# mLSTM pair in layer 1: chunk-state layout, inter-chunk scan, value matmuls and output normalisation

A Trainium2 kernel in Tile, reviewed for correctness before it was run.

## The reference

~~~python
import jax
import jax.numpy as jnp
from jax import lax
import numpy as np
D_MODEL = 1024
BATCH = 1
SEQ = 512
DEPTH = 2
GRID_W = 64
CTX_LEN = 256
D_FF = 4 * D_MODEL
D_MIX = D_MODEL
CHUNK = 64
Q_BLOCK = 128
EPS = 1e-6
ROPE_THETA = 10000.0
GLA_H = 8
GLA_DK = D_MIX // (4 * GLA_H)
GLA_DV = D_MIX // (2 * GLA_H)
GLA_LR = 16
GLA_TAU = 16.0
ATT_H = 8
ATT_KV = 2
ATT_HD = D_MIX // (2 * ATT_H)
ML_H = 8
ML_HD = D_MIX // (2 * ML_H)
ML_D = ML_H * ML_HD
CONV_W = 3
RET_H = 8
RET_HD = D_MIX // (2 * RET_H)
RET_D = RET_H * RET_HD
AB_SIZES = (GLA_H * GLA_DK, GLA_H * GLA_DK, GLA_H * GLA_DV, GLA_H * GLA_DV, GLA_LR, GLA_LR, ATT_H * ATT_HD, ATT_KV * ATT_HD, ATT_KV * ATT_HD)
AB_IN = sum(AB_SIZES)
CD_SIZES = (ML_D, ML_D, RET_D, RET_D, RET_D, RET_D)
CD_IN = sum(CD_SIZES)
N_EVEN = (DEPTH + 1) // 2
N_ODD = DEPTH // 2
kernel_name = 'hybrid_gla_gqa_mlstm_retention_dit'
def rmsnorm(x, g):
    xf = x.astype(jnp.float32)
    y = xf * lax.rsqrt(jnp.mean(xf * xf, axis=-1, keepdims=True) + EPS)
    return (y * g.astype(jnp.float32)).astype(x.dtype)
def modulate(x, g, shift, scale):
    return rmsnorm(x, g) * (1.0 + scale) + shift
def sq_relu_mlp(h, w1, w2):
    return jnp.square(jax.nn.relu(h @ w1)) @ w2
def heads(t, n_heads):
    b, l, _ = t.shape
    return t.reshape(b, l, n_heads, -1).transpose(0, 2, 1, 3)
def merge(t):
    b, h, l, d = t.shape
    return t.transpose(0, 2, 1, 3).reshape(b, l, h * d)
def split_cols(u, sizes):
    return jnp.split(u, np.cumsum(sizes)[:-1].tolist(), axis=-1)
def flip_seq(t):
    return jnp.flip(t, axis=2)
def grid_angles(n_tokens, head_dim):
    n_rows = n_tokens // GRID_W
    rows, cols = jnp.meshgrid(jnp.arange(n_rows), jnp.arange(GRID_W), indexing='ij')
    axis_dim = head_dim // 2
    inv_freq = ROPE_THETA ** (-jnp.arange(0, axis_dim, 2, dtype=jnp.float32) / axis_dim)
    ang_r = rows.reshape(-1, 1).astype(jnp.float32) * inv_freq
    ang_c = cols.reshape(-1, 1).astype(jnp.float32) * inv_freq
    return ang_r, ang_c
def rope_axis(x, ang):
    x1, x2 = jnp.split(x, 2, axis=-1)
    cos, sin = jnp.cos(ang), jnp.sin(ang)
    return jnp.concatenate([x1 * cos - x2 * sin, x1 * sin + x2 * cos], axis=-1)
def axial_rope(x, ang_r, ang_c):
    xf = x.astype(jnp.float32)
    half = x.shape[-1] // 2
    y = jnp.concatenate([rope_axis(xf[..., :half], ang_r), rope_axis(xf[..., half:], ang_c)], axis=-1)
    return y.astype(x.dtype)
def short_conv(x, w, b):
    y = lax.conv_general_dilated(x, w[:, None, :], window_strides=(1,), padding=[(CONV_W // 2, CONV_W // 2)],
                                 dimension_numbers=('NWC', 'WIO', 'NWC'), feature_group_count=x.shape[-1])
    return y + b
def gla_dir(q, k, v, log_g, state0, want_out):
    bsz, nh, length, dk = q.shape
    dv = v.shape[-1]
    n = length // CHUNK
    q, k, v, lg = (t.reshape(bsz, nh, n, CHUNK, t.shape[-1]) for t in (q, k, v, log_g))
    b = jnp.cumsum(lg.astype(jnp.float32), axis=3)
    b_end = b[:, :, :, -1:, :]
    u = jnp.einsum('bhncd,bhnce->bhnde', k * jnp.exp(b_end - b), v)
    decay = jnp.exp(b_end[:, :, :, 0, :])
    def step(s, inp):
        dec, uc = inp
        return dec[..., None] * s + uc, s
    s_final, s_start = lax.scan(step, state0, (jnp.moveaxis(decay, 2, 0), jnp.moveaxis(u, 2, 0)))
    if not want_out:
        return None, s_final
    s_start = jnp.moveaxis(s_start, 0, 2)
    qd = q * jnp.exp(b)
    ki = k * jnp.exp(-b)
    tril = jnp.tril(jnp.ones((CHUNK, CHUNK), dtype=bool))
    a = jnp.where(tril, jnp.einsum('bhnid,bhnjd->bhnij', qd, ki), 0.0)
    o = jnp.einsum('bhnij,bhnje->bhnie', a, v) + jnp.einsum('bhnid,bhnde->bhnie', qd, s_start)
    return o.reshape(bsz, nh, length, dv).astype(v.dtype), s_final
def mlstm_dir(q, k, v, i_pre, logf, state0, want_out):
    bsz, nh, length, d = q.shape
    n = length // CHUNK
    q, k, v = (t.reshape(bsz, nh, n, CHUNK, d) for t in (q, k, v))
    ig = i_pre.reshape(bsz, nh, n, CHUNK).astype(jnp.float32)
    b = jnp.cumsum(logf.reshape(bsz, nh, n, CHUNK).astype(jnp.float32), axis=-1)
    b_end = b[..., -1]
    a = b_end[..., None] - b + ig
    m_loc = jnp.max(a, axis=-1)
    w = jnp.exp(a - m_loc[..., None])
    u_c = jnp.einsum('bhnc,bhncd,bhnce->bhnde', w, k, v)
    u_n = jnp.einsum('bhnc,bhncd->bhnd', w, k)
    def step(carry, inp):
        c_s, n_s, m_s = carry
        be, ml, uc, un = inp
        m_new = jnp.maximum(be + m_s, ml)
        s_old = jnp.exp(be + m_s - m_new)
        s_new = jnp.exp(ml - m_new)
        new = (s_old[..., None, None] * c_s + s_new[..., None, None] * uc,
               s_old[..., None] * n_s + s_new[..., None] * un, m_new)
        return new, carry
    final, starts = lax.scan(step, state0, tuple(jnp.moveaxis(t, 2, 0) for t in (b_end, m_loc, u_c, u_n)))
    if not want_out:
        return None, final
    c_st, n_st, m_st = (jnp.moveaxis(t, 0, 2) for t in starts)
    tril = jnp.tril(jnp.ones((CHUNK, CHUNK), dtype=bool))
    dmat = jnp.where(tril, b[..., :, None] - b[..., None, :] + ig[..., None, :], -jnp.inf)
    m_inter = b + m_st[..., None]
    m_i = jnp.maximum(m_inter, jnp.max(dmat, axis=-1))
    qk = jnp.einsum('bhnid,bhnjd->bhnij', q, k) * jnp.exp(dmat - m_i[..., None])
    s_inter = jnp.exp(m_inter - m_i)
    num = jnp.einsum('bhnij,bhnje->bhnie', qk, v) + s_inter[..., None] * jnp.einsum('bhnid,bhnde->bhnie', q, c_st)
    den = jnp.sum(qk, axis=-1) + s_inter * jnp.einsum('bhnid,bhnd->bhni', q, n_st)
    h = num / jnp.maximum(jnp.abs(den), jnp.exp(-m_i))[..., None]
    return h.reshape(bsz, nh, length, d).astype(v.dtype), final
def bidir_two_stream(scan_dir, lat_fwd, lat_bwd, ctx_fwd, ctx_bwd, state0, ctx_out):
    ctx_of, st_f = scan_dir(*ctx_fwd, state0, ctx_out)
    lat_of, _ = scan_dir(*lat_fwd, st_f, True)
    ctx_ob, st_b = scan_dir(*[flip_seq(t) for t in ctx_bwd], state0, ctx_out)
    lat_ob, _ = scan_dir(*[flip_seq(t) for t in lat_bwd], st_b, True)
    lat = lat_of + flip_seq(lat_ob)
    ctx = ctx_of + flip_seq(ctx_ob) if ctx_out else None
    return lat, ctx
def softmax_attend(q, k, v):
    s = jnp.einsum('bkgqd,bksd->bkgqs', q, k).astype(jnp.float32) * (q.shape[-1] ** -0.5)
    p = jax.nn.softmax(s, axis=-1).astype(v.dtype)
    return jnp.einsum('bkgqs,bksd->bkgqd', p, v)
def blocked_attend(q, k, v):
    bsz, nkv, g, length, d = q.shape
    nb = length // Q_BLOCK
    qb = jnp.moveaxis(q.reshape(bsz, nkv, g, nb, Q_BLOCK, d), 3, 0)
    ob = lax.map(lambda blk: softmax_attend(blk, k, v), qb)
    return jnp.moveaxis(ob, 0, 3).reshape(bsz, nkv, g, length, d)
def group_q(q):
    b, h, l, d = q.shape
    return q.reshape(b, ATT_KV, h // ATT_KV, l, d)
def mix_ab(ul, uc, w_gate, b_gate, gla_g, qk_g, ctx_out):
    lat, cx = split_cols(ul, AB_SIZES), split_cols(uc, AB_SIZES)
    n_lat = ul.shape[1]
    def gla_streams(p):
        q = heads(p[0], GLA_H) * GLA_DK ** -0.5
        k, v = heads(p[1], GLA_H), heads(p[2], GLA_H)
        lg_f, lg_b = (heads(jax.nn.log_sigmoid((lr @ w_gate[d] + b_gate[d]).astype(jnp.float32)) / GLA_TAU, GLA_H)
                      for d, lr in enumerate((p[4], p[5])))
        return (q, k, v, lg_f), (q, k, v, lg_b)
    lat_f, lat_b = gla_streams(lat)
    ctx_f, ctx_b = gla_streams(cx)
    s0 = jnp.zeros((ul.shape[0], GLA_H, GLA_DK, GLA_DV), jnp.float32)
    o_lat, o_ctx = bidir_two_stream(gla_dir, lat_f, lat_b, ctx_f, ctx_b, s0, ctx_out)
    def gla_out(o, g):
        return merge(rmsnorm(o, gla_g)) * jax.nn.silu(g)
    ang_r, ang_c = grid_angles(n_lat, ATT_HD)
    def q_of(p):
        return rmsnorm(heads(p[6], ATT_H), qk_g[0])
    def kv_of(p):
        return rmsnorm(heads(p[7], ATT_KV), qk_g[1]), heads(p[8], ATT_KV)
    k_l, v_l = kv_of(lat)
    k_c, v_c = kv_of(cx)
    q_l = axial_rope(q_of(lat), ang_r, ang_c)
    k_l = axial_rope(k_l, ang_r, ang_c)
    k_all = jnp.concatenate([k_c, k_l], axis=2)
    v_all = jnp.concatenate([v_c, v_l], axis=2)
    att_l = merge(blocked_attend(group_q(q_l), k_all, v_all).reshape(q_l.shape))
    y_lat = jnp.concatenate([gla_out(o_lat, lat[3]), att_l], axis=-1)
    if not ctx_out:
        return y_lat, None
    q_c = q_of(cx)
    att_c = merge(softmax_attend(group_q(q_c), k_c, v_c).reshape(q_c.shape))
    return y_lat, jnp.concatenate([gla_out(o_ctx, cx[3]), att_c], axis=-1)
def mix_cd(ul, uc, conv_w, conv_b, w_qkv, w_gate, b_gate, ml_g, skip, decay_logit, ret_g, ctx_out):
    lat, cx = split_cols(ul, CD_SIZES), split_cols(uc, CD_SIZES)
    bsz, n_lat = ul.shape[0], ul.shape[1]
    def ml_streams(p):
        xc = jax.nn.silu(short_conv(p[0], conv_w, conv_b))
        xch = heads(xc, ML_H)
        q = jnp.einsum('bhld,hde->bhle', xch, w_qkv[0])
        k = jnp.einsum('bhld,hde->bhle', xch, w_qkv[1])
        v = jnp.einsum('bhld,hde->bhle', heads(p[0], ML_H), w_qkv[2])
        gin = jnp.concatenate([merge(q), merge(k), merge(v)], axis=-1)
        dirs = []
        for d in range(2):
            z = jnp.swapaxes((gin @ w_gate[d] + b_gate[d]).astype(jnp.float32), 1, 2)
            dirs.append((q * ML_HD ** -0.5, k, v, z[:, :ML_H], jax.nn.log_sigmoid(z[:, ML_H:])))
        return xc, dirs[0], dirs[1]
    xc_l, lat_f, lat_b = ml_streams(lat)
    xc_c, ctx_f, ctx_b = ml_streams(cx)
    s0 = (jnp.zeros((bsz, ML_H, ML_HD, ML_HD), jnp.float32), jnp.zeros((bsz, ML_H, ML_HD), jnp.float32),
          jnp.zeros((bsz, ML_H), jnp.float32))
    h_lat, h_ctx = bidir_two_stream(mlstm_dir, lat_f, lat_b, ctx_f, ctx_b, s0, ctx_out)
    def ml_out(h, xc, z):
        return (merge(rmsnorm(h, ml_g)) + skip * xc) * jax.nn.silu(z)
    ang_r, ang_c = grid_angles(n_lat, RET_HD)
    log_decay = jax.nn.log_sigmoid(decay_logit.astype(jnp.float32))
    def ret_streams(p, rotate):
        q, k, v = heads(p[2], RET_H), heads(p[3], RET_H), heads(p[4], RET_H)
        if rotate:
            q, k = axial_rope(q, ang_r, ang_c), axial_rope(k, ang_r, ang_c)
        q = q * RET_HD ** -0.5
        lg = [jnp.broadcast_to(log_decay[d][None, :, None, None], k.shape) for d in range(2)]
        return (q, k, v, lg[0]), (q, k, v, lg[1])
    rl_f, rl_b = ret_streams(lat, True)
    rc_f, rc_b = ret_streams(cx, False)
    s0r = jnp.zeros((bsz, RET_H, RET_HD, RET_HD), jnp.float32)
    r_lat, r_ctx = bidir_two_stream(gla_dir, rl_f, rl_b, rc_f, rc_b, s0r, ctx_out)
    def ret_out(o, g):
        return merge(rmsnorm(o, ret_g)) * jax.nn.silu(g)
    y_lat = jnp.concatenate([ml_out(h_lat, xc_l, lat[1]), ret_out(r_lat, lat[5])], axis=-1)
    if not ctx_out:
        return y_lat, None
    return y_lat, jnp.concatenate([ml_out(h_ctx, xc_c, cx[1]), ret_out(r_ctx, cx[5])], axis=-1)
def setup_inputs(seed: int = 0) -> dict:
    key = jax.random.key(seed)
    ks = iter(jax.random.split(key, 32))
    def nrm(shape, s):
        return jax.random.normal(next(ks), shape, jnp.float32) * s
    f_bias = jnp.linspace(3.0, 6.0, ML_H, dtype=jnp.float32)
    ret_logit = jnp.log(2.0 ** (5.0 + jnp.arange(RET_H, dtype=jnp.float32)) - 1.0)
    return {
        'x': nrm((BATCH, SEQ, D_MODEL), 1.0),
        'c': nrm((BATCH, D_MODEL), 1.0),
        'ctx': nrm((BATCH, CTX_LEN, D_MODEL), 1.0),
        'c_ctx': nrm((D_MODEL,), 1.0),
        'ada_w': nrm((DEPTH, D_MODEL, 6 * D_MODEL), D_MODEL ** -0.5),
        'ada_b': nrm((DEPTH, 6 * D_MODEL), 0.02),
        'norm_g': 1.0 + nrm((DEPTH, 4, D_MODEL), 0.05),
        'w_out': nrm((DEPTH, D_MIX, D_MODEL), D_MIX ** -0.5),
        'mlp_w1': nrm((DEPTH, D_MODEL, D_FF), D_MODEL ** -0.5),
        'mlp_w2': nrm((DEPTH, D_FF, D_MODEL), D_FF ** -0.5),
        'ab_w_in': nrm((N_EVEN, D_MODEL, AB_IN), D_MODEL ** -0.5),
        'gla_w_gate': nrm((N_EVEN, 2, GLA_LR, GLA_H * GLA_DK), GLA_LR ** -0.5),
        'gla_b_gate': nrm((N_EVEN, 2, GLA_H * GLA_DK), 0.02),
        'gla_norm_g': 1.0 + nrm((N_EVEN, GLA_DV), 0.05),
        'att_qk_norm_g': 1.0 + nrm((N_EVEN, 2, ATT_HD), 0.05),
        'cd_w_in': nrm((N_ODD, D_MODEL, CD_IN), D_MODEL ** -0.5),
        'ml_conv_w': nrm((N_ODD, CONV_W, ML_D), CONV_W ** -0.5),
        'ml_conv_b': nrm((N_ODD, ML_D), 0.02),
        'ml_w_qkv': nrm((N_ODD, 3, ML_H, ML_HD, ML_HD), ML_HD ** -0.5),
        'ml_w_gate': nrm((N_ODD, 2, 3 * ML_D, 2 * ML_H), (3 * ML_D) ** -0.5),
        'ml_b_gate': jnp.concatenate([nrm((N_ODD, 2, ML_H), 0.1), f_bias + nrm((N_ODD, 2, ML_H), 0.1)], axis=-1),
        'ml_norm_g': 1.0 + nrm((N_ODD, ML_HD), 0.05),
        'ml_skip': 1.0 + nrm((N_ODD, ML_D), 0.05),
        'ret_decay_logit': ret_logit + nrm((N_ODD, 2, RET_H), 0.1),
        'ret_norm_g': 1.0 + nrm((N_ODD, RET_HD), 0.05),
    }
def reference(x, c, ctx, c_ctx, ada_w, ada_b, norm_g, w_out, mlp_w1, mlp_w2, ab_w_in, gla_w_gate, gla_b_gate,
              gla_norm_g, att_qk_norm_g, cd_w_in, ml_conv_w, ml_conv_b, ml_w_qkv, ml_w_gate, ml_b_gate, ml_norm_g,
              ml_skip, ret_decay_logit, ret_norm_g):
    lat, cx = x, ctx
    for layer in range(DEPTH):
        ctx_out = layer < DEPTH - 1
        g = norm_g[layer]
        mod_l = jnp.split((jax.nn.silu(c) @ ada_w[layer] + ada_b[layer])[:, None, :], 6, axis=-1)
        mod_c = jnp.split(jax.nn.silu(c_ctx) @ ada_w[layer] + ada_b[layer], 6, axis=-1)
        ul = modulate(lat, g[0], mod_l[0], mod_l[1])
        uc = modulate(cx, g[0], mod_c[0], mod_c[1])
        j = layer // 2
        if layer % 2 == 0:
            yl, yc = mix_ab(ul @ ab_w_in[j], uc @ ab_w_in[j], gla_w_gate[j], gla_b_gate[j], gla_norm_g[j],
                            att_qk_norm_g[j], ctx_out)
        else:
            yl, yc = mix_cd(ul @ cd_w_in[j], uc @ cd_w_in[j], ml_conv_w[j], ml_conv_b[j], ml_w_qkv[j],
                            ml_w_gate[j], ml_b_gate[j], ml_norm_g[j], ml_skip[j], ret_decay_logit[j],
                            ret_norm_g[j], ctx_out)
        lat = lat + mod_l[2] * rmsnorm(yl @ w_out[layer], g[1])
        lat = lat + mod_l[5] * rmsnorm(sq_relu_mlp(modulate(lat, g[2], mod_l[3], mod_l[4]), mlp_w1[layer], mlp_w2[layer]), g[3])
        if ctx_out:
            cx = cx + mod_c[2] * rmsnorm(yc @ w_out[layer], g[1])
            cx = cx + mod_c[5] * rmsnorm(sq_relu_mlp(modulate(cx, g[2], mod_c[3], mod_c[4]), mlp_w1[layer], mlp_w2[layer]), g[3])
    return lat
_drawn_inputs = setup_inputs
def setup_inputs(seed=0):
    import zlib
    import numpy as np
    out = dict(_drawn_inputs(seed))
    spreads = {}
    factors = {'gla_b_gate': 7.603,
     'att_qk_norm_g': 8.0,
     'ml_conv_b': 3.916,
     'ml_norm_g': 30.167,
     'ml_skip': 31.104,
     'ret_norm_g': 23.725,
     'gla_norm_g': 3.093}
    for name, (base, spread) in spreads.items():
        noise = np.random.default_rng([zlib.crc32(name.encode()), seed]).standard_normal(out[name].shape)
        drawn = base * np.exp(spread * noise) if base else spread * noise
        out[name] = jnp.asarray(drawn.astype(out[name].dtype))
    for name, factor in factors.items():
        out[name] = (out[name] * factor).astype(out[name].dtype)
    return out
~~~

## The kernel before

This version passed the check below.

Parts that the change does not touch are left out, as marked.

~~~python
from contextlib import ExitStack, contextmanager
import numpy as np
import concourse.bass as bass
import concourse.tile as tile
from concourse import mybir
F32 = mybir.dt.float32
F32R = mybir.dt.float32r
I32 = mybir.dt.int32
AF = mybir.ActivationFunctionType
ALU = mybir.AluOpType
AX = mybir.AxisListType
PSUM = bass.MemoryType.PSUM
DRAM = bass.MemoryType.DRAM
D = 1024
NT = 6
TOK = 768
NCTX = 256
DFF = 4096
EPS = 1e-6
def _consts():
    f = np.float32
    p = np.arange(128)
# ... lines 23 to 95 left out
_P_CONST = ["ident", "asel"]
_L0_CONST = ["trif", "trib", "sxf", "sxb", "indf", "indb", "diag2", "upper", "greset", "wgm"]
_ROPE = ["cos", "sin"]
# ... lines 99 to 101 left out
_CORDER = _P_CONST + _L0_CONST + _ROPE + ["rsel"] + _L1M_CONST + _L1S_CONST + _L1R_CONST
# ... lines 103 to 112 left out
PLAN = {
# ... lines 114 to 120 left out
class Kern:
# ... lines 122 to 125 left out
    def T(self, pool, shape, dt=F32, tag=None, bufs=None):
# ... lines 127 to 131 left out
        return pool.tile(shape, dt, name=nm, tag=tag or nm, **kw)
    @contextmanager
    def pool(self, name, side=None, space=None, bufs=1):
# ... lines 135 to 139 left out
        with self.tc.tile_pool(**kw) as p:
# ... lines 141 to 151 left out
    def pm(self):
        return self.T(self.ps, [128, 512], F32, tag="M", bufs=1)
    def po(self):
        return self.T(self.ps, [128, 512], F32, tag="O", bufs=1)
    def pmo(self):
# ... lines 157 to 203 left out
    def ada_steps(self, layer, parts, ps):
        nc = self.nc
        W = self.a["ada_w"][layer]
# ... lines 207 to 243 left out
    def ada_part(self, layer, part, pool):
        nc = self.nc
        W = self.a["ada_w"][layer]
# ... lines 247 to 273 left out
    def startup(self, uT):
        nc = self.nc
        W = self.a["ada_w"][0]
# ... lines 277 to 343 left out
    def prep(self, xt, gs, sh, un, uT, col):
# ... lines 345 to 349 left out
        for b in range(2):
            h = slice(b * 512, (b + 1) * 512)
            nc.vector.scalar_tensor_tensor(out=un[:, h], in0=un[:, h], scalar=r, in1=sh[:, h], op0=ALU.mult, op1=ALU.add)
            pt = self.pb()
# ... lines 354 to 363 left out
    def post_halves(self, ss, xt, yg, out=None):
# ... lines 365 to 367 left out
        for m in range(2):
            h = slice(m * 512, (m + 1) * 512)
            nc.vector.scalar_tensor_tensor(out=xt[:, h], in0=yg[:, h], scalar=r, in1=xt[:, h], op0=ALU.mult, op1=ALU.add)
            nc.sync.dma_start(out=out[:, h], in_=xt[:, h])
# ... lines 372 to 391 left out
    def mm3(self, out, st, mv, start, stop):
        mm = self.nc.tensor.matmul
        mm(out, st[0], mv[0], start=start, stop=False)
        mm(out, st[0], mv[1], start=False, stop=False)
        mm(out, st[1], mv[0], start=False, stop=stop)
    def proj_tok(self, *args, **kw):
        for _ in self.proj_steps(*args, **kw):
            pass
    def proj_steps(self, W, segs, uT, tiles, evac, both=False, w=None):
        n = sum(w for _, w in segs)
        w = w or self.w_cols(W, segs)
# ... lines 403 to 432 left out
    def w_out_unit(self, layer, k, xw=None, into=None):
        nc, W = self.nc, self.a["w_out"][layer]
        def dm(raw):
            if layer == 0 and k >= 4:
                nc.sync.dma_start(out=raw[0:64, :], in_=W[512 + (k - 4) * 64:576 + (k - 4) * 64, :])
                nc.sync.dma_start(out=raw[64:128, :], in_=W[768 + (k - 4) * 64:832 + (k - 4) * 64, :])
# ... lines 439 to 443 left out
    def out_proj(self, layer, ws, yT, src, dst, uT, rest, xw, tiles, tc0, shared=0):
        nc = self.nc
        W = self.a["w_out"][layer]
# ... lines 447 to 475 left out
    def mlp(self, layer, uT, n, hp, hpool, yacc, xw, spans, done, side=iter(())):
# ... lines 477 to 484 left out
        def matmuls(w1, ps, s0, s1):
            for k in range(8):
                st = [w1[i][:, k * 128:(k + 1) * 128] for i in range(2)]
                mv = [uT[i][k // 4][:, k % 4, s0:s1] for i in range(2)]
                for p, c0, c1 in ps:
                    if c0 <= s0 and s1 <= c1:
                        self.mm3(p[:, s0 - c0:s1 - c0], st, mv, k == 0, k == 7)
        def wide():
# ... lines 493 to 509 left out
        def hidden(b):
            hT = [self.big(r, F32R, n) for r in hp]
            w2, f = [], 0
            if b == 0:
                f = 3 if n > 512 else 4
                w1 = [load1(x) for x in range(3)] + [load1(x, self.w1, ("wh", "wl")) for x in range(3, f)]
                o, m = [(self.po(), 0, 512)], (self.pm(), 512 if n > 512 else 0, n)
                ps = [o + [m], wide(), wide()] if n > 512 else [o, wide(), wide(), [m]]
                for s in spans[0]:
# ... lines 519 to 532 left out
        def second(b, hT, w2):
            for t in range(nt):
                y = yacc(t)
                ss = self.T(self.cst, [128, 2], F32, tag="ss2", bufs=4) if b == 7 else None
                for m in range(2):
                    ps = self.pmo()
                    for f in range(4):
                        st = [hT[i][:, f, t * 128:(t + 1) * 128] for i in range(2)]
                        mv = [w2[f][i][:, m * 512:(m + 1) * 512] for i in range(2)]
                        self.mm3(ps, st, mv, f == 0, f == 3)
                    if m == 0 and t in PLAN["side"]:
                        next(side, None)
                    dst = y[:, m * 512:(m + 1) * 512]
# ... lines 546 to 563 left out
    def gla(self, ga, gqk, gv, lr, done):
# ... lines 565 to 592 left out
        nc.scalar.copy(lrT, pt[:, :768])
        Xs = [(self.T(ga, [128, 768]), self.T(ga, [128, 256])) for _ in range(2)]
        for X, XC in Xs:
            nc.gpsimd.memset(X, 0.0)
            nc.gpsimd.memset(XC, 0.0)
        for p in range(4):
# ... lines 599 to 620 left out
            E = expo(pc, 1.0, "E")
# ... lines 622 to 644 left out
            nc.vector.tensor_tensor(out=dec, in0=dec, in1=C["greset"], op=ALU.mult)
            D0 = self.T(ga, [128, 768], F32, tag="t1", bufs=2)
            nc.scalar.copy(D0[:, :704].rearrange("p (e s) -> p e s", s=11), dec.unsqueeze(1).to_broadcast([128, 64, 11]))
            pu = self.pa()
            for c in range(12):
# ... lines 650 to 657 left out
            U = self.T(ga, [128, 768], F32, tag="Ei", bufs=1)
# ... lines 659 to 662 left out
            for h in range(2):
                X, XC = Xs[h]
                for d in range(2):
                    r = slice(64 * h + 32 * d, 64 * h + 32 * d + 32)
                    xc = XC[r].rearrange("p (e c) -> p e c", c=4)
                    if d == 0:
                        nc.vector.tensor_tensor_scan(out=X[r, 0:704], data0=D0[r, :704], data1=U[r, :704], initial=0.0, op0=ALU.mult, op1=ALU.add)
                        nc.gpsimd.tensor_copy(xc[:, :, 1:4], X[r, 0:704].rearrange("p (e s) -> p e s", s=11)[:, :, 0:3])
                    else:
                        nc.vector.tensor_tensor_scan(out=X[r, 3:707][:, ::-1], data0=D0[r, :704][:, ::-1], data1=U[r, :704][:, ::-1],
                                                     initial=0.0, op0=ALU.mult, op1=ALU.add)
                        nc.gpsimd.tensor_copy(xc[:, :, 0:3], X[r, 3:707].rearrange("p (e s) -> p e s", s=11)[:, :, 8:11])
            yield
            pA = []
            for d in range(2):
                pa = self.pa()
                for t in range(6):
                    for h in range(2):
                        g = slice(32 * (2 * h + d), 32 * (2 * h + d) + 32)
                        for cc in range(2):
                            s = slice(t * 128 + cc * 64, t * 128 + cc * 64 + 64)
                            mm(pa[64 * cc:64 * cc + 64, h * 512 + t * 64:h * 512 + t * 64 + 64], kiT[g, s], qdT[g, s], start=True, stop=True)
                pA.append(pa.rearrange("p (h n) -> p h n", h=2)[:, :, :384])
# ... lines 686 to 692 left out
            nc.vector.tensor_tensor(out=Av, in0=Av, in1=C["diag2"].unsqueeze(1).to_broadcast([128, 12, 64]), op=ALU.mult)
            po = self.pa()
            for kind in range(2):
                for x in range(12):
                    t, h = divmod(x, 2)
                    for cc in range(2):
                        c = 2 * t + cc
                        R = slice(64 * cc, 64 * cc + 64)
                        o = po[R, x * 64:(x + 1) * 64]
                        if kind == 0:
                            mm(o, As[R, (h * 6 + t) * 64:(h * 6 + t) * 64 + 64], gv[p][R, t * 128 + h * 64:t * 128 + h * 64 + 64], start=x in (0, 8), stop=False)
                        else:
                            st = Xs[h][0][:, c - 1:c + 693:11] if c >= 4 else Xs[h][1].rearrange("p (e c) -> p e c", c=4)[:, :, c]
                            mm(o, qdT[:, t * 128 + cc * 64:t * 128 + cc * 64 + 64], st, start=False, stop=x in (7, 11))
            yield
            t1 = self.T(ga, [128, 768], F32, tag="t1", bufs=2)
            ov = po[:, :768].rearrange("p (x i) -> p x i", i=64)
            self.norm_heads(ov, 12, t1.rearrange("p (x i) -> p x i", i=64), gqk[p].rearrange("p (x i) -> p x i", i=64))
            done(p)
# ... lines 712 to 789 left out
    def attention(self, at, qs_d, kst, av, yA, fill, gating):
# ... lines 791 to 797 left out
        early = self.T(self.w1, [128, 1024], F32R, tag="wl").bitcast(F32)
        o0 = self.coff["rsel"][0]
        nc.sync.dma_start(out=sel, in_=self.a["cst"][:8, o0:o0 + 512])
        self.ne, es = 0, []
        st = lambda: self.T(self.cst, [128, 16], F32, tag="st", bufs=16)[:, :8]
# ... lines 803 to 830 left out
        def values(t, P, rs):
            nk = 2 if t < 2 else 6
            po = self.po()
            for kt in range(nk):
                PT = []
# ... lines 836 to 846 left out
                for kv in range(2):
                    mm(po[64 * kv:64 * kv + 64, :], av[:, kt * 128 + kv * 64:kt * 128 + kv * 64 + 64], PT[kv], start=kt == 0, stop=kt == nk - 1)
            nc.vector.reciprocal(rs, rs)
            pt = self.pb()
# ... lines 851 to 856 left out
            R = self.T(at, [128, 512], F32, tag="PT", bufs=4)
            nc.scalar.copy(R, pt)
            o = early[:, t * 512:(t + 1) * 512] if t < 2 else R
            nc.vector.tensor_tensor(out=o, in0=po, in1=R, op=ALU.mult)
            held.append((t, o))
            if t == 1:
# ... lines 863 to 874 left out
        S, V = scores(), all_values()
# ... lines 876 to 881 left out
    def layer0(self):
# ... lines 883 to 887 left out
        W = a["ab_w_in"][0]
        with self.pool("mx") as mx:
# ... lines 890 to 899 left out
            with self.pool("ga") as ga:
# ... lines 901 to 920 left out
                qsteps = self.proj_steps(W, [(1568, 512)], uT, range(NT), ev2)
                ada = (x for parts in ((2, 3), (4,)) for x in self.ada_steps(0, parts, self.po()))
                gla = self.gla(ga, [gqk[:, p] for p in range(4)], [gv[:, p] for p in range(4)], lr,
                               lambda p: nc.sync.dma_start(out=on_d[p * 128:(p + 1) * 128, :], in_=gqk[:, p]))
# ... lines 925 to 942 left out
            def yA():
                yT[1] = [self.big(self.r1, F32R) for _ in range(2)]
                yT[0] = [self.big(self.r1, F32R) for _ in range(2)]
                return yT[1]
            pairs = iter(range(4))
            def gating():
                for p in (next(pairs),):
                    x = self.T(at, [128, 1536], F32, tag="gate", bufs=2).rearrange("p (i n) -> p i n", i=2)
                    on, sg, i = x[:, 0:1], x[:, 1:2], 0
# ... lines 952 to 966 left out
        with self.pool("xw", bufs=3) as xw, self.pool("h0") as h0:
# ... lines 968 to 970 left out
            with self.pool("p5") as p5, self.pool("ya") as yap:
# ... lines 972 to 1013 left out
                for _ in ada:
                    pass
                for _ in self.spill_tok(2048, self.next_u, range(NT), self.rv_d, False, True, rvw, p5):
                    pass
    def spill_tok(self, c0, uT, tiles, dst, rope, both=True, w=None, pool=None):
        nc = self.nc
        def ev(t, ps):
            st = self.T(pool or self.sp, [128, 512], F32, tag="sp", bufs=2)
            nc.scalar.copy(st, ps)
            if rope and t >= 2:
                v = st.rearrange("p (o h c) -> p o h c", o=1, h=8)
                t1 = self.T(self.sp, [128, 512], F32, tag="sq", bufs=1).rearrange("p (o h c) -> p o h c", o=1, h=8)
# ... lines 1026 to 1028 left out
    def spill_ch(self, c0, uT, dst, both=True):
# ... lines 1030 to 1034 left out
        yield from self.proj_ch_steps(self.a["cd_w_in"][0], c0, uT, 256, ev, both)
    def mlstm_in(self, m1, uT, cc, xc, qkv, xs_d):
        nc, a = self.nc, self.a
        mm = nc.tensor.matmul
# ... lines 1039 to 1065 left out
        for p in range(4):
            for src, js in ((xc[:, p], (0, 1)), (xin[:, p], (2,))):
                mv = [self.T(m1, [128, 768], F32R, tag=t, bufs=1) for t in ("sh", "sl")]
                self.split(mv[0], mv[1], src)
                for j in js:
                    ps = self.pa()
                    st = [wh[:, 4 * j + p], wl[:, 4 * j + p]]
                    for s0, s1 in ((0, 512), (512, 768)):
                        self.mm3(ps[:, s0:s1], st, [m[:, s0:s1] for m in mv], True, True)
                    nc.scalar.activation(out=qkv[j][:, p], in_=ps[:, :768], func=AF.Copy, scale=0.125 if j == 0 else 1.0)
        pg = self.pa()
        for s0, s1 in ((0, 512), (512, 768)):
            for k in range(12):
                g = k % 4
                mm(pg[32 * g:32 * g + 32, s0:s1], wg[:, k], qkv[k // 4][:, k % 4, s0:s1], start=k < 4, stop=k >= 8)
        return pg
    def mlstm_rows(self, m2, pg, cols, so, gsel):
        nc, a = self.nc, self.a
        mm = nc.tensor.matmul
        C = self.load_consts(m2, _L1S_CONST, rows=64)
# ... lines 1086 to 1095 left out
        R = lambda: self.T(m2, [40, 768])
# ... lines 1097 to 1105 left out
        F, B = slice(0, 8), slice(32, 40)
        scan = nc.vector.tensor_tensor_scan
        MR = C["mreset"]
        scan(out=b[F], data0=MR[F], data1=lf[F], initial=0.0, op0=ALU.mult, op1=ALU.add)
        scan(out=b[B][:, ::-1], data0=MR[B][:, ::-1], data1=lf[B][:, ::-1], initial=0.0, op0=ALU.mult, op1=ALU.add)
        scan(out=m[F], data0=lf[F], data1=ig[F], initial=0.0, op0=ALU.add, op1=ALU.max)
        scan(out=m[B, 0:256][:, ::-1], data0=lf[B, 0:256][:, ::-1], data1=ig[B, 0:256][:, ::-1], initial=0.0, op0=ALU.add, op1=ALU.max)
        scan(out=m[B, 256:768][:, ::-1], data0=lf[B, 256:768][:, ::-1], data1=ig[B, 256:768][:, ::-1], initial=m[B, 0:1], op0=ALU.add, op1=ALU.max)
        c, r = ig, b
        nc.vector.tensor_tensor(out=c, in0=ig, in1=b, op=ALU.subtract)
# ... lines 1116 to 1138 left out
        nc.scalar.activation(out=gd, in_=gd, func=AF.Exp, scale=-1.0)
        r_d, s_d, so_d = self.T(self.dram, [64, 512]), self.T(self.dram, [64, 512]), self.T(self.dram, [64, 8])
        for d in range(2):
            k = slice(32 * d, 32 * d + 8)
            nc.sync.dma_start(out=r_d[k], in_=r[k, 256:768])
            nc.sync.dma_start(out=s_d[k], in_=s[k])
            nc.sync.dma_start(out=so_d[k], in_=sl[k])
        for d in range(2):
            for h in range(2):
                src = so_d[32 * d + h:32 * d + 8:2, 0:5].unsqueeze(0).to_broadcast([64, 4, 5])
                nc.sync.dma_start(out=so[64 * h:64 * h + 64, d], in_=src)
        pt = self.pa()
        o = lambda i: (i * 40 if i < 12 else 512 + (i - 12) * 40)
# ... lines 1152 to 1154 left out
            nc.tensor.transpose(pt[:, o(i):o(i) + 40], x, self.C["ident"][:40, :40])
        nc.scalar.copy(cols[:, 0:12], pt[:, 0:480].rearrange("p (i n) -> p i n", n=40))
        nc.scalar.copy(cols[:, 12:14], pt[:, 512:592].rearrange("p (i n) -> p i n", n=40))
        return r_d, s_d
    def t2(self, pool):
        return self.T(pool, [128, 512], F32, tag="t2", bufs=10)
    def t3(self, pool):
        return self.T(pool, [128, 780], F32, tag="t3", bufs=4)
    def mlstm_pair(self, m3, p, qkv, cols, so, r_d, s_d, Xs, om_d):
        nc = self.nc
        mm = nc.tensor.matmul
        qT, kT, vT = (x[:, p] for x in qkv)
        tr = lambda dst, src: nc.tensor.transpose(dst, src, self.C["ident"])
        pv = self.pa()
        for t in range(6):
            tr(pv[:, t * 128:(t + 1) * 128], vT[:, t * 128:(t + 1) * 128])
        va = self.t3(m3).rearrange("p (x e) -> p x e", e=65)
        nc.gpsimd.memset(va[:, :, 64:65], 1.0)
        nc.scalar.copy(va[:, :, 0:64], pv[:, :768].rearrange("p (x e) -> p x e", e=64))
        pk = self.pa()
        for t in range(6):
            tr(pk[:, t * 128:(t + 1) * 128], kT[:, t * 128:(t + 1) * 128])
        kw = []
        for d in range(2):
            k = self.t3(m3)[:, :768]
            wc = cols[:, 0:6, 32 * d + 2 * p:32 * d + 2 * p + 2].unsqueeze(3).to_broadcast([128, 6, 2, 64])
            nc.vector.tensor_tensor(out=k.rearrange("p (t h e) -> p t h e", t=6, h=2),
                                    in0=pk[:, :768].rearrange("p (t h e) -> p t h e", t=6, h=2), in1=wc, op=ALU.mult)
            kw.append(k)
        yield
        for d in range(2):
            pu = self.pb()
            for t in range(6):
                s = tile_slot(t)[d]
                if s is None:
                    continue
                for h in range(2):
                    mm(pu[64 * h:64 * h + 64, s * 65:(s + 1) * 65], kw[d][:, t * 128 + 64 * h:t * 128 + 64 * h + 64], va[:, 2 * t + h], start=True, stop=True)
            U = self.T(m3, [128, 325], F32, tag="U", bufs=1)
            nc.scalar.copy(U.rearrange("p (e s) -> p s e", s=5), pu[:, :325].rearrange("p (s e) -> p s e", s=5))
            D0 = self.T(m3, [128, 325], F32, tag="D0", bufs=1)
            nc.scalar.copy(D0.rearrange("p (e s) -> p e s", s=5), so[:, d, p].unsqueeze(1).to_broadcast([128, 65, 5]))
            for h in range(2):
                k = slice(64 * h, 64 * h + 64)
                X = Xs[d][h]
                st = 1 if d == 0 else -1
                nc.vector.tensor_tensor_scan(out=X[k][:, ::st], data0=D0[k][:, ::st], data1=U[k][:, ::st], initial=0.0, op0=ALU.mult, op1=ALU.add)
        yield
        P = [[None, None], [None, None]]
        for h in range(2):
            k = slice(64 * h, 64 * h + 64)
            pS = self.pb()
            for t in range(4):
                x = slice(256 + t * 128, 384 + t * 128)
                mm(pS[:, t * 128:(t + 1) * 128], kT[k, x], qT[k, x], start=True, stop=True)
            for d in range(2):
                row = 32 * d + 2 * p + h
                e = self.t2(m3)
                nc.sync.dma_start(out=e, in_=r_d[row:row + 1, :].to_broadcast([128, 512]))
                for t in range(4):
                    nc.scalar.activation(out=e[:, t * 128:(t + 1) * 128], in_=e[:, t * 128:(t + 1) * 128], func=AF.Exp, bias=cols[:, 6 + t, row:row + 1])
                sg = 1 if d == 0 else -1
                ev = e.rearrange("p (t i) -> p t i", t=4)
                nc.gpsimd.affine_select(out=ev, in_=ev, pattern=[[0, 4], [sg, 128]], compare_op=ALU.is_ge, fill=0.0, base=0, channel_multiplier=-sg)
                nc.vector.tensor_tensor(out=e, in0=e, in1=pS, op=ALU.mult)
                P[d][h] = e
        yield
        hs = []
        for d in range(2):
            si = self.t2(m3)
            for h in range(2):
                row = 32 * d + 2 * p + h
                nc.sync.dma_start(out=si[64 * h:64 * h + 64, :], in_=s_d[row:row + 1, :].to_broadcast([64, 512]))
            nc.vector.tensor_tensor(out=si, in0=si, in1=qT[:, 256:768], op=ALU.mult)
            po = self.pa()
            for kind in range(2):
                for t in range(4):
                    for h in range(2):
                        o0 = (t // 2) * 512 + ((t % 2) * 2 + h) * 65
                        x = slice(t * 128, (t + 1) * 128)
                        last = t % 2 == 1 and h == 1
                        if kind == 0:
                            mm(po[:, o0:o0 + 65], P[d][h][:, x], va[:, 2 * (t + 2) + h], start=t % 2 == 0 and h == 0, stop=False)
                        else:
                            c = t + 1 - d
                            mm(po[:, o0:o0 + 65], si[:, x], Xs[d][h][:, c::5], start=False, stop=last)
            pv4 = po.rearrange("p (b n) -> p b n", b=2)[:, :, :260].rearrange("p b (x e) -> p b x e", e=65)
            dn = self.T(self.cst, [128, 16], F32, tag="st", bufs=16)[:, :8]
            d4 = dn.rearrange("p (b x) -> p b x", b=2)
            nc.scalar.activation(out=d4, in_=pv4[:, :, :, 64], func=AF.Abs)
            gc = cols[:, 10:14, 32 * d + 2 * p:32 * d + 2 * p + 2]
            d3 = dn.rearrange("p (t h) -> p t h", t=4)
            nc.vector.tensor_tensor(out=d3, in0=d3, in1=gc, op=ALU.max)
            nc.vector.reciprocal(dn, dn)
            hh = self.t2(m3)
            nc.vector.tensor_tensor(out=hh.rearrange("p (b x e) -> p b x e", b=2, e=64), in0=pv4[:, :, :, 0:64],
                                    in1=d4.unsqueeze(3).to_broadcast([128, 2, 4, 64]), op=ALU.mult)
            hs.append(hh)
        nc.vector.tensor_tensor(out=hs[0], in0=hs[0], in1=hs[1], op=ALU.add)
        x8 = lambda ap: ap.rearrange("p (x e) -> p x e", e=64)
        self.norm_heads(x8(hs[0]), 8, x8(hs[1]), x8(hs[0]))
        nc.gpsimd.dma_start(out=om_d[p * 128:(p + 1) * 128, :], in_=hs[0])
        yield
    def retention_tabs(self, sp):
        return self.T(sp, [128, 8, 2]), self.T(sp, [128, 8, 2]), self.T(sp, [128, 8, 5]), self.T(sp, [128, 8, 128]), self.T(sp, [128, 2, 24])
    def retention_setup(self, m3, tabs):
        nc, a = self.nc, self.a
        qa, kb, lam, Ds, lt = tabs
        C = self.load_consts(m3, _L1R_CONST, self.t2(m3))
        lg, tmp = lt[:, 0], lt[:, 1]
        dl = a["ret_decay_logit"][0]
        nc.sync.dma_start(out=lg[:, 0:16], in_=dl.rearrange("(o d) h -> o (d h)", o=1).to_broadcast([128, 16]))
        for d in range(2):
            nc.sync.dma_start(out=lg[64 * d:64 * d + 64, 16:24], in_=dl[d:d + 1].to_broadcast([64, 8]))
        nc.scalar.activation(out=tmp, in_=lg, func=AF.Abs)
        nc.scalar.activation(out=tmp, in_=tmp, func=AF.Exp, scale=-1.0)
        nc.scalar.activation(out=tmp, in_=tmp, func=AF.Ln, bias=1.0)
        nc.vector.scalar_tensor_tensor(out=lg, in0=lg, scalar=0.0, in1=tmp, op0=ALU.min, op1=ALU.subtract)
        for d in range(2):
            nc.scalar.activation(out=qa[:, :, d], in_=lg[:, 8 * d:8 * d + 8], func=AF.Exp, scale=C["rexp"][:, d:d + 1])
            nc.scalar.activation(out=kb[:, :, d], in_=lg[:, 8 * d:8 * d + 8], func=AF.Exp, scale=C["rexp"][:, 2 + d:3 + d])
        nc.vector.tensor_scalar(out=qa, in0=qa, scalar1=0.125, scalar2=None, op0=ALU.mult)
        nc.scalar.activation(out=lam, in_=lg[:, 16:24].unsqueeze(2).to_broadcast([128, 8, 5]), func=AF.Exp, scale=128.0)
        nc.gpsimd.memset(lam[0:64, :, 0:1], 0.0)
        nc.gpsimd.memset(lam[64:128, :, 4:5], 0.0)
        for i in range(2):
            h4 = slice(4 * i, 4 * i + 4)
            b4 = self.t2(m3).rearrange("p (h j) -> p h j", h=4)
            over = lambda ap: ap.unsqueeze(1).to_broadcast([128, 4, 128])
            col = lambda d: lg[:, 8 * d + 4 * i:8 * d + 4 * i + 4].unsqueeze(2).to_broadcast([128, 4, 128])
            nc.vector.tensor_tensor(out=Ds[:, h4], in0=over(C["df"]), in1=col(0), op=ALU.mult)
            nc.gpsimd.tensor_tensor(out=b4, in0=over(C["db"]), in1=col(1), op=ALU.mult)
            nc.vector.tensor_tensor(out=Ds[:, h4], in0=Ds[:, h4], in1=b4, op=ALU.add)
            nc.scalar.activation(out=Ds[:, h4], in_=Ds[:, h4], func=AF.Exp)
            nc.gpsimd.tensor_tensor(out=Ds[:, h4], in0=Ds[:, h4], in1=over(C["md"]), op=ALU.mult)
    def retention_load(self, p, src):
        keep = self.T(self.r1, [128, 3072], F32, tag="big", bufs=4)
        stage = self.T(self.r1, [128, 3072], F32, tag="big", bufs=4)
# ... lines 1293 to 1322 left out
    def retention_mid(self, rp, p, front, tabs, Xs):
# ... lines 1324 to 1329 left out
        for h in range(2):
# ... lines 1331 to 1337 left out
            U = self.T(rp, [128, 325], F32, tag="U", bufs=1)[:, :320]
            nc.scalar.copy(U.rearrange("p (e s) -> p s e", s=5), pu[:, :320].rearrange("p (s e) -> p s e", s=5))
            D0 = self.T(rp, [128, 325], F32, tag="D0", bufs=1)[:, :320]
            nc.scalar.copy(D0.rearrange("p (e s) -> p e s", s=5), lam[:, 2 * p + h].unsqueeze(1).to_broadcast([128, 64, 5]))
            X = Xs[h]
            nc.vector.tensor_tensor_scan(out=X[0:64, 0:320], data0=D0[0:64], data1=U[0:64], initial=0.0, op0=ALU.mult, op1=ALU.add)
            nc.vector.tensor_tensor_scan(out=X[64:128, 1:321][:, ::-1], data0=D0[64:128][:, ::-1], data1=U[64:128][:, ::-1], initial=0.0, op0=ALU.mult, op1=ALU.add)
            kk = slice(64 * h, 64 * h + 64)
            pS = self.pb()
            for t in range(4):
                x = slice(t * 128, (t + 1) * 128)
                mm(pS[:, x], qkT[kk, 512 + t * 128:640 + t * 128], qkT[kk, x], start=True, stop=True)
            P = self.t2(rp)
# ... lines 1351 to 1353 left out
        return Ps
    def retention_back(self, front, Ps, Xs, on):
        mm = self.nc.tensor.matmul
        qdT, qkT, kd, v = front
        po = self.po()
        for t in range(4):
            for h in range(2):
                o = po[:, (2 * t + h) * 64:(2 * t + h + 1) * 64]
                mm(o, Ps[h][:, t * 128:(t + 1) * 128], v[:, (t + 2) * 128 + 64 * h:(t + 2) * 128 + 64 * h + 64], start=t == 0 and h == 0, stop=False)
                mm(o, qdT[:, (2 * t + h) * 128:(2 * t + h + 1) * 128], Xs[h][:, t + 1:t + 1 + 316:5], start=False, stop=t == 3 and h == 1)
        x8 = lambda ap: ap.rearrange("p (x e) -> p x e", e=64)
        self.norm_heads(x8(po), 8, x8(on), x8(on))
    def layer1(self):
        nc, a = self.nc, self.a
        uT = self.next_u
        dr = lambda shape: self.T(self.dram, shape)
        rq_d, rk_d, rv_d = dr([TOK, 512]), dr([TOK, 512]), self.rv_d
        z_d, g_d, xs_d, om_d = dr([512, 512]), dr([512, 512]), dr([512, 512]), dr([512, 512])
        with ExitStack() as es:
            sp = self.sp = es.enter_context(self.pool("sp"))
            C = self.load_consts(sp, _ROPE)
            self.ropec = C["cos"].rearrange("p (t c) -> p t c", t=4)
            self.ropes = C["sin"].rearrange("p (t c) -> p t c", t=4)
            cv = self.T(sp, [20, 128])
            nc.sync.dma_start(out=cv[0:12, :], in_=a["ml_conv_w"][0].rearrange("w (k p) -> (w k) p", p=128))
            nc.sync.dma_start(out=cv[12:16, :], in_=a["ml_conv_b"][0].rearrange("(k p) -> k p", p=128))
            nc.sync.dma_start(out=cv[16:20, :], in_=a["ml_skip"][0].rearrange("(k p) -> k p", p=128))
            pt = self.pb()
            nc.tensor.transpose(pt[:, :20], cv, self.C["ident"][:20, :20])
            cc = self.T(sp, [128, 20])
            nc.scalar.copy(cc, pt[:, :20])
            gains = self.T(sp, [128, 2])
            for j, nm in enumerate(("ml_norm_g", "ret_norm_g")):
                for h in range(2):
                    nc.sync.dma_start(out=gains[64 * h:64 * h + 64, j:j + 1], in_=a[nm][0].unsqueeze(1))
            xc = self.big(self.r1)
            qkv = [self.big(self.r1) for _ in range(3)]
            cols = self.T(sp, [128, 14, 40])
            so = self.T(sp, [128, 2, 4, 5])
            gsel = self.load_consts(sp, _L1M_CONST)["gsel"]
            toks = (x for args in ((1536, uT, range(NT), rk_d, True), (1024, uT, range(2, NT), rq_d, True))
                    for x in self.spill_tok(*args))
            with self.pool("m1") as m1:
                pg = self.mlstm_in(m1, uT, cc, xc, qkv, xs_d)
            tabs = self.retention_tabs(es.enter_context(self.pool("tb")))
            with self.pool("m2") as m2:
                r_d, s_d = self.mlstm_rows(m2, pg, cols, so, gsel)
            for _ in range(PLAN["pre"]):
                next(toks)
            with self.pool("m3") as m3:
                Xs = [[self.T(m3, [128, 325]) for _ in range(2)] for _ in range(2)]
                for x in Xs[0] + Xs[1]:
                    nc.gpsimd.memset(x, 0.0)
                z, g = self.spill_ch(512, uT, z_d), self.spill_ch(2560, uT, g_d)
                pairs = (x for p in range(4) for x in self.mlstm_pair(m3, p, qkv, cols, so, r_d, s_d, Xs, om_d))
                src = (rq_d, rk_d, rv_d)
                loads, mid = {}, {}
                yM, yR = [], []
                def gate(p, on, mul, gain, add, yh, yl):
                    if on is None:
                        on = self.t2(m3)
                        nc.gpsimd.dma_start(out=on, in_=om_d[p * 128:(p + 1) * 128, :])
                    pt = self.pb()
                    for t in range(4):
                        nc.tensor.transpose(pt[:, t * 128:(t + 1) * 128], on[:, t * 128:(t + 1) * 128], self.C["ident"])
                    sz = self.t2(m3)
                    nc.gpsimd.dma_start(out=sz, in_=mul[p * 128:(p + 1) * 128, :])
                    if add is None:
                        nc.vector.scalar_tensor_tensor(out=sz, in0=pt, scalar=gain, in1=sz, op0=ALU.mult, op1=ALU.mult)
                    else:
                        xs = self.t2(m3)
                        nc.gpsimd.dma_start(out=xs, in_=add[p * 128:(p + 1) * 128, :])
                        nc.vector.scalar_tensor_tensor(out=xs, in0=pt, scalar=gain, in1=xs, op0=ALU.mult, op1=ALU.add)
                        nc.vector.tensor_tensor(out=sz, in0=sz, in1=xs, op=ALU.mult)
                    self.split(yh[:, p], yl[:, p], sz)
                fr, ons = {}, {}
                ws, tails, uT3 = [], [], []
                def load(p):
                    loads[p] = self.retention_load(p, src)
                def ret_front(p):
                    fr[p] = self.retention_front(m3, p, loads[p], tabs)
                def ret_mid(p):
                    mid[p] = self.retention_mid(m3, p, fr[p], tabs, Xs[p % 2])
                def ret_back(p):
                    ons[p] = self.t2(m3)
                    self.retention_back(fr[p], mid[p], Xs[p % 2], ons[p])
                def y_tiles(_):
                    for y in (yM, yR):
                        tiles = [self.T(self.r2, [128, 3072], F32R, tag="big", bufs=4) for _ in range(2)]
                        y += [x[:, :2048].rearrange("p (k n) -> p k n", k=4) for x in tiles]
                        tails.append([x[:, 2048:] for x in tiles])
                def w_next(k):
                    if k == 7:
                        tiles = [self.T(self.r1, [128, 3072], F32R, tag="big", bufs=4) for _ in range(2)]
                        uT3.append([x[:, :2048].rearrange("p (k n) -> p k n", k=4) for x in tiles])
                        tails.append([x[:, 2048:] for x in tiles])
                    ws.append(self.w_out_unit(1, k, into=tails[k - 5] if k > 4 else None))
                ops = {"P": lambda _: next(pairs), "t": lambda _: next(toks), "z": lambda _: next(z), "g": lambda _: next(g),
                       "L": load, "F": ret_front, "U": ret_mid, "B": ret_back, "D": lambda _: self.retention_setup(m3, tabs), "Y": y_tiles, "w": w_next,
                       "M": lambda p: gate(p, None, z_d, gains[:, 0:1], xs_d, *yM),
                       "R": lambda p: gate(p, ons[p], g_d, gains[:, 1:2], None, *yR)}
# ... lines 1455 to 1460 left out
        with self.pool("xw1", bufs=3) as xw, self.pool("h1") as h1, self.pool("p7") as p7:
            self.out_proj(1, ws, lambda i, k: (yM[i] if k < 4 else yR[i])[:, k % 4], lambda t: self.xs2[t * 128:(t + 1) * 128, :],
                          lambda t: self.xs1[t * 128:(t + 1) * 128, :], uT3, p7, xw, range(2, NT), 256, 7)
            mods, yacc, last = [], [], []
            def acc(i):
                if i == len(yacc):
                    yacc.append(self.T(p7, [128, 1024], F32, tag="t4", bufs=7))
                return yacc[i]
            def done(i, m, y, ss):
# ... lines 1470 to 1472 left out
                if m == 0:
                    last[:] = [self.T(xw, [128, 1024], F32, tag="xl", bufs=3) for _ in range(2)]
                    nc.sync.dma_start(out=last[0], in_=self.xs1[t * 128:(t + 1) * 128, :])
                xt, yg = last
                (nc.gpsimd if i == 3 and m == 0 else nc.vector).tensor_tensor(out=yg[:, m * 512:(m + 1) * 512], in0=y, in1=mods[0][:, m * 512:(m + 1) * 512], op=ALU.mult)
                if m:
                    self.post_halves(ss, xt, yg, self.out[0, i * 128:(i + 1) * 128, :])
# ... lines 1480 to 1498 left out
_INS = ["x", "c", "ctx", "c_ctx", "ada_w", "ada_b", "norm_g", "w_out", "mlp_w1", "mlp_w2", "ab_w_in", "gla_w_gate", "gla_b_gate",
        "gla_norm_g", "att_qk_norm_g", "cd_w_in", "ml_conv_w", "ml_conv_b", "ml_w_qkv", "ml_w_gate", "ml_b_gate", "ml_norm_g",
        "ml_skip", "ret_decay_logit", "ret_norm_g"]
def kernel(**inputs):
    import concourse.bacc as _bacc
    from concourse.bass_utils import run_bass_kernel_spmd as _run
    nc = _bacc.Bacc("TRN2", target_bir_lowering=False, num_devices=1)
    arrays, aps = {}, {}
    for name in _INS + ["cst"]:
        arr = const_array() if name == "cst" else np.ascontiguousarray(inputs[name])
        arrays[f"in_{name}_dram"] = arr
        aps[name] = nc.dram_tensor(f"in_{name}_dram", arr.shape, mybir.dt.from_np(arr.dtype), kind="ExternalInput").ap()
    out = nc.dram_tensor("out_0_dram", (1, 512, 1024), F32, kind="ExternalOutput").ap()
# ... lines 1512 to 1516 left out
~~~

## The change

Both heads of a pair now share one state tile per direction, head h on partitions 64h to 64h+63, so one 128-partition scan replaces two half-height scans. The inter-chunk matmul contracts only its own head's 64 partitions, which makes the zero-filled other half and its memsets unnecessary. The four state tiles are now used as two sets alternating by pair. Head h's outputs go to PSUM bank h, and the denominator and output views are re-indexed so the result in SBUF stays in token-tile, head, channel order.

~~~diff
--- before.py
+++ after.py
@@ -1193,13 +1193,10 @@
             U = self.T(m3, [128, 325], F32, tag="U", bufs=1)
             nc.scalar.copy(U.rearrange("p (e s) -> p s e", s=5), pu[:, :325].rearrange("p (s e) -> p s e", s=5))
             D0 = self.T(m3, [128, 325], F32, tag="D0", bufs=1)
             nc.scalar.copy(D0.rearrange("p (e s) -> p e s", s=5), so[:, d, p].unsqueeze(1).to_broadcast([128, 65, 5]))
-            for h in range(2):
-                k = slice(64 * h, 64 * h + 64)
-                X = Xs[d][h]
-                st = 1 if d == 0 else -1
-                nc.vector.tensor_tensor_scan(out=X[k][:, ::st], data0=D0[k][:, ::st], data1=U[k][:, ::st], initial=0.0, op0=ALU.mult, op1=ALU.add)
+            st = 1 if d == 0 else -1
+            nc.vector.tensor_tensor_scan(out=Xs[d][:, ::st], data0=D0[:, ::st], data1=U[:, ::st], initial=0.0, op0=ALU.mult, op1=ALU.add)
         yield
         P = [[None, None], [None, None]]
         for h in range(2):
             k = slice(64 * h, 64 * h + 64)
@@ -1229,26 +1226,26 @@
             po = self.pa()
             for kind in range(2):
                 for t in range(4):
                     for h in range(2):
-                        o0 = (t // 2) * 512 + ((t % 2) * 2 + h) * 65
+                        o0 = h * 512 + t * 65
                         x = slice(t * 128, (t + 1) * 128)
-                        last = t % 2 == 1 and h == 1
+                        k = slice(64 * h, 64 * h + 64)
                         if kind == 0:
-                            mm(po[:, o0:o0 + 65], P[d][h][:, x], va[:, 2 * (t + 2) + h], start=t % 2 == 0 and h == 0, stop=False)
+                            mm(po[:, o0:o0 + 65], P[d][h][:, x], va[:, 2 * (t + 2) + h], start=t == 0, stop=False)
                         else:
                             c = t + 1 - d
-                            mm(po[:, o0:o0 + 65], si[:, x], Xs[d][h][:, c::5], start=False, stop=last)
-            pv4 = po.rearrange("p (b n) -> p b n", b=2)[:, :, :260].rearrange("p b (x e) -> p b x e", e=65)
+                            mm(po[:, o0:o0 + 65], si[k, x], Xs[d][k, c::5], start=False, stop=t == 3)
+            pv4 = po.rearrange("p (h n) -> p h n", h=2)[:, :, :260].rearrange("p h (t e) -> p h t e", e=65)
             dn = self.T(self.cst, [128, 16], F32, tag="st", bufs=16)[:, :8]
-            d4 = dn.rearrange("p (b x) -> p b x", b=2)
+            d4 = dn.rearrange("p (t h) -> p h t", h=2)
             nc.scalar.activation(out=d4, in_=pv4[:, :, :, 64], func=AF.Abs)
             gc = cols[:, 10:14, 32 * d + 2 * p:32 * d + 2 * p + 2]
             d3 = dn.rearrange("p (t h) -> p t h", t=4)
             nc.vector.tensor_tensor(out=d3, in0=d3, in1=gc, op=ALU.max)
             nc.vector.reciprocal(dn, dn)
             hh = self.t2(m3)
-            nc.vector.tensor_tensor(out=hh.rearrange("p (b x e) -> p b x e", b=2, e=64), in0=pv4[:, :, :, 0:64],
+            nc.vector.tensor_tensor(out=hh.rearrange("p (t h e) -> p h t e", h=2, e=64), in0=pv4[:, :, :, 0:64],
                                     in1=d4.unsqueeze(3).to_broadcast([128, 2, 4, 64]), op=ALU.mult)
             hs.append(hh)
         nc.vector.tensor_tensor(out=hs[0], in0=hs[0], in1=hs[1], op=ALU.add)
         x8 = lambda ap: ap.rearrange("p (x e) -> p x e", e=64)
@@ -1401,12 +1398,10 @@
             for _ in range(PLAN["pre"]):
                 next(toks)
             with self.pool("m3") as m3:
                 Xs = [[self.T(m3, [128, 325]) for _ in range(2)] for _ in range(2)]
-                for x in Xs[0] + Xs[1]:
-                    nc.gpsimd.memset(x, 0.0)
                 z, g = self.spill_ch(512, uT, z_d), self.spill_ch(2560, uT, g_d)
-                pairs = (x for p in range(4) for x in self.mlstm_pair(m3, p, qkv, cols, so, r_d, s_d, Xs, om_d))
+                pairs = (x for p in range(4) for x in self.mlstm_pair(m3, p, qkv, cols, so, r_d, s_d, Xs[p % 2], om_d))
                 src = (rq_d, rk_d, rv_d)
                 loads, mid = {}, {}
                 yM, yR = [], []
                 def gate(p, on, mul, gain, add, yh, yl):
~~~

## The check

The check is the build for the chip, then a run in the instruction-level simulator with its race detector on. The run must end, and the outputs must be finite and agree with the reference within bounds. The ways it can end:

A. it passes
B. a data race: two accesses to the same memory (SBUF, PSUM or DRAM) that nothing orders, a PSUM bank conflict among them
C. a semaphore race: a wait that different increments can meet, or an increment or clear that is not ordered with a wait and can change what the wait sees
D. deadlock or hang: instructions wait on each other for ever, whether the build finds the cycle, the simulator stops, or the run times out
E. NaN or inf turns up in an output or on the way
F. wrong values: finite, but they differ from the reference by more than the check allows
G. a read of memory that was never written or still holds another tile's data, or an access out of bounds
H. the build refuses the kernel: no space, an operand or instruction that the hardware rules do not allow, or a check of the builder such as low-precision accumulation
I. the chip stops the program with an error

## The review, before the run

**Uninitialised reads of `Xs`.** This is the first risk, because the memset loop is gone.
- In the mLSTM, the scan into `Xs[d][:, ::st]` writes all 128×325 elements. `U` and `D0` are full too: `pu` is filled for both heads and five slots, and `D0` comes from `so[:, d, p]`, loaded for both halves.
- Reads use `c::5` with c = 1..4 for d=0 and 0..3 for d=1, which is 65 columns inside 325.
- Retention borrows the same tiles. It writes `X[0:64, 0:320]` and `X[64:128, 1:321]`, then reads `t + 1:t + 1 + 316:5`, which is columns 1 to 319. Both halves cover that without a memset.

**Sharing `Xs` between pairs and with retention.** The generator finishes pair p before it starts p+1, and pair p takes `Xs[p % 2]`.
- Pair p+2 rewrites the tiles pair p read, so Tile must order a scan after the earlier matmuls. These are ordinary tile accesses, so the dependency is tracked.
- The old version needed the opposite halves to stay zero, so it could pass only if every retention scan came after the last mLSTM value matmul. The operation order is unchanged.

**Scan semantics.** Each partition scans independently. `D0` is zero at the reset slot of each channel, as before. Both inputs start at partition 0, so there is no quadrant mismatch.

**Row tiles and PSUM banks.** The inter-chunk matmul now has K=64, at rows 0-63 for h=0 and rows 64-127 for h=1. The Trainium skill's PSUM page says writes from different row tiles into one bank and quadrant collide.
- With `o0 = h * 512 + t * 65`, head 0 writes only bank 0 and head 1 only bank 1, so each bank sees one row tile.
- The earlier offset `(t // 2) * 512` would have mixed the two row tiles in a bank. The new one does not.
- The preceding K=128 matmuls use the whole row range, and in-order issue puts them first.

**Accumulation flags.** In each bank, t=0 of kind 0 has `start=True` and clears that bank over all 128 partitions.
- t=1..3 then overwrite disjoint 65-column ranges whose bits are clear.
- Kind 1 adds to all four ranges and stops at t=3.
- The interleaving by h is harmless because the banks differ. The last column used is 4×65 = 260, below 512.

**Operands.** `si[k, x]` is [64,128] and `Xs[d][k, c::5]` is [64,65]. Both start at 64h and both are F32. `kT[k, x]` against `qT[k, x]` already uses the same partition form.

**Output indexing.** `pv4` is [128, h, t, 65].
- `d4` views `dn` as "p (t h) -> p h t", so element (h,t) sits at 2t+h. `d3` and `gc` use (t,h) at 2t+h. The old b·4+(t%2)·2+h is the same number.
- `hh` as "p (t h e) -> p h t e" puts the result at (2t+h)·64+e, the order that `norm_heads` and the gate's four 128-column transposes already consumed.
- The multiply has three free dimensions per operand. `in0` already had three that do not merge, and `wc` already gave `in1` such a pattern.

**Numerics.** The terms removed were products with exact zeros. The recurrence, the `max` against `gc` and the reciprocal are unchanged.

**Slots and deadlock.** No tile is added and no tag count changes: `t2` stays 10, `t3` 4, `U` and `D0` 1. Alternating state sets only removes waits. Yield counts are the same, so the operation list still lines up.

**Least trusted place.** It is the K=128 then K=64 accumulation into `po`, with its bank assignment. The second is the direct negative-step slice `Xs[d][:, ::st]` on a tile; earlier code sliced partitions first. Both check out: one row tile per bank, and tiles already accept direct strided slices such as `Xs[h][0][:, c - 1:c + 693:11]`.

Chances: A 90%, B 2%, C 0.5%, D 1%, E 0.5%, F 2.5%, G 1%, H 2%, I 0.5%.

Forecast: A.

## The result

The version passed the check. It also gave the right result on a Trainium2 chip.

## Which parts matter

Each of these was run through the same check:

- the change without its part at lines 1197 to 1201 (from `for h in range(2):`) of the kernel before: was refused by the build ("IndexError: too many indices for AP: access pattern is 1-dimensional, but 2 were indexed /   line 1456, in layer1: ops[c](seen[c]) /   line 1449, in <lambda>: ops = {"P": lambda _: next(pairs), "t": lambda _: next(toks), "z": lambda _: next(z), "g": lambda _: next(g),")
- the change without its part at lines 1233 to 1243 (from `o0 = (t // 2) * 512 + ((t % 2) * 2 + h) * 65`) of the kernel before: was refused by the build ("IndexError: too many indices for AP: access pattern is 1-dimensional, but 2 were indexed /   line 1453, in layer1: ops[c](seen[c]) /   line 1446, in <lambda>: ops = {"P": lambda _: next(pairs), "t": lambda _: next(toks), "z": lambda _: next(z), "g": lambda _: next(g),")

## Why

The run and the chip decide that the version is right. The reasons below come from reading the code, because the two runs with a part left out stop before any value is computed.

**Every state column that is read has been written.** With the memset loop gone, the pair relies on `out=Xs[d][:, ::st]`, which writes all 128 partitions and all 325 columns. `U` is copied whole from `pu[:, :325]`, which both heads fill for five slots. `D0` is copied whole from `so[:, d, p]`. The reads `Xs[d][k, c::5]` stay inside: c runs 1 to 4 for d=0 and 0 to 3 for d=1.

Retention borrows the same tiles and reads `t + 1:t + 1 + 316:5`, columns 1 to 319 on all partitions. Its scans write columns 0 to 319 on the lower half and 1 to 320 on the upper half, so it needs no memset either. A pair matmul still contracting 128 partitions would mix both heads' states (not run).

**Sharing the tiles.** Pair p uses `Xs[p % 2]`, and the generator expression finishes one pair before it starts the next. Pair p+2's scan comes after pair p's matmuls in code order, so Tile tracks the write after the read.

Retention scans fill both halves of a tile. The old pair code needed the halves it did not scan to stay zero, and it passed. In that order, which is among the lines left out, no retention scan can precede a pair's last use of a tile. The new code asks for less of that order.

**Row tiles and banks.** The second-kind matmul now contracts 64 rows, starting at partition 0 or 64. The Trainium skill's PSUM page says that writes from different row tiles into one bank and quadrant collide. `o0 = h * 512 + t * 65` gives head 0 one bank and head 1 the next, so each bank sees one row tile of that kind. The old `(t // 2) * 512` would have put both heads in each bank (not run).

**Accumulation flags.** `start=t == 0` clears each head's bank once, before its other ranges are written. The ranges of t=1 to 3 are disjoint and their bits are clear, so they overwrite, and the second kind adds.

With the new offset and the old `start=t % 2 == 0 and h == 0`, t=2 of head 0 would clear bank 0 again. On the chip the t=0 and t=1 partial sums would then be overwritten by the second kind, and bank 1 would have no start at all (not run).

**Output order.** `d4` as "p (t h) -> p h t" and `hh` as "p (t h e) -> p h t e" place (h, t) at 2t+h. `d3`, `gc` and the 128-column transposes in `gate` already expect that. Keeping the old `hh` view would have the same shape, so it would build, but it would put (h, t) at 4h+t: wrong values (not run).

**What the runs with a part left out show.** Keeping the old scan loop or the old matmul block gives "IndexError: too many indices for AP: access pattern is 1-dimensional, but 2 were indexed". `Xs[d]` is now a tile, so `Xs[d][h]` selects one row, and the following `[:, ...]` has one index too many. The `Xs[p % 2]` passed to `mlstm_pair` and both users there must change together.

**Not settled.** No run tests the bank choice, the start flag, the `hh` view or the missing memset alone. No run shows whether keeping the memsets would have mattered, or what the change does to the running time.

## On a chip

A simulator pass alone may leave open whether the two heads' row tiles really stay clear of each other in PSUM, since the Trainium skill's PSUM page describes that collision, with error 1004 or silently wrong sums, from chip measurements. The code keeps them apart by bank, and the result above says that the kernel also gave the right result on a Trainium2 chip.

## The review in hindsight

The forecast was right. The deciding step was to treat the shorter contraction as a change of row tile, and then to check "head 0 writes only bank 0 and head 1 only bank 1" against `o0 = h * 512 + t * 65`, together with the start flag per bank. The argument about `Xs` was also sound: the old version's need for zero halves bounds the order of operations in the lines left out.

One suspicion was closed with weak support. For the direct negative-step slice `Xs[d][:, ::st]`, the review cited `Xs[h][0][:, c - 1:c + 693:11]`, which has a positive step. The printed negative steps, such as `X[r, 3:707][:, ::-1]` and `b[B][:, ::-1]`, all act on a slice already taken. The pass, not that line, settles the point.

## What to carry to other kernels

When a matmul's contraction is cut to part of the partitions, check which PSUM banks and quadrants the resulting row tiles write, and keep unordered writes from different row tiles of one tiling mode out of one bank and quadrant. When outputs move between banks, recount the start flags: where groups interleave in a bank, as here, check that each bank and 32-partition quadrant written gets one start, before its other ranges are written. When a memset goes, list every reader of the tile, borrowers included, and match the partitions and columns read against those written. When a nested list of tiles becomes a flat one, every user must change with it; here each old user left behind stopped the build with an index error.
